# A change to a kernel

A Trainium2 kernel in raw Bass. Each change is traced through the code before it is run; then its result is given, and at the end why.

## The inputs

From the reference program:

~~~python
D_MODEL = 1024
BATCH = 1
SEQ = 512
DEPTH = 1
D_MIX = D_MODEL
N_MIXERS = 4
GROUP_W = D_MIX // N_MIXERS
HEAD_DIM = 64
N_HEADS_G = GROUP_W // HEAD_DIM
SSD_STATE = 128
SSD_CONV = 4
SSD_CHUNK = 128
RWKV_DECAY_LORA = 32
RWKV_A_LORA = 32
RWKV_GATE_LORA = 64
RWKV_GN_EPS = 64e-5
GLA_DK = GROUP_W // 2
GLA_HEAD_K = GLA_DK // N_HEADS_G
GLA_GATE_LORA = 16
GLA_GATE_TAU = 16.0
GLA_CHUNK = 64
MLSTM_CONV = 4
MLSTM_CHUNK = 64
N_EXPERTS = 32
TOP_K = 4
D_EXPERT = D_MODEL
SWIGLU_LIMIT = 7.0
SWIGLU_ALPHA = 1.702
EXPERT_BLOCK = 128
PLE_DIM = 256
DEEPNORM_ALPHA = (2 * DEPTH) ** 0.25
DEEPNORM_BETA = (8 * DEPTH) ** -0.25
LN_EPS = 1e-5
NORM_EPS = 1e-5
SSD_SPLITS = (GROUP_W, GROUP_W, SSD_STATE, SSD_STATE, N_HEADS_G)
RWKV_SPLITS = (GROUP_W, GROUP_W, GROUP_W, RWKV_DECAY_LORA, RWKV_A_LORA, RWKV_GATE_LORA)
GLA_SPLITS = (GLA_DK, GLA_DK, GROUP_W, GLA_GATE_LORA, GROUP_W)
MLSTM_SPLITS = (GROUP_W, GROUP_W, GROUP_W, N_HEADS_G, N_HEADS_G, GROUP_W)
DEPTH_2 = 2
def setup_inputs(seed=0):
    out = dict(first_inputs(seed))
    for name, value in second_inputs(seed + 1).items():
        if name != "x":
            out[name + "_2"] = value
    return out
def setup_inputs(seed=0):
    import zlib
    import numpy as np
    out = dict(_drawn_inputs(seed))
    spreads = {}
    factors = {'mlstm_i_b': 8.0,
     'da_lambda_2': 3.295,
     'da_norm_g_2': 21.443,
     'hg_lb_fwd_2': 8.0,
     'hg_lb_bwd_2': 8.0,
     'hg_norm_g_2': 29.585,
     'conv_b_2': 6.618,
     'mem_2': 3.163,
     'w_mem_kv_2': 3.192}
    for name, (base, spread) in spreads.items():
        noise = np.random.default_rng([zlib.crc32(name.encode()), seed]).standard_normal(out[name].shape)
        drawn = base * np.exp(spread * noise) if base else spread * noise
        out[name] = __import__('jax').numpy.asarray(drawn.astype(out[name].dtype))
    for name, factor in factors.items():
        out[name] = (out[name] * factor).astype(out[name].dtype)
    return out
~~~

## The kernel

This version passes the check below. Parts that the changes do not touch are left out, as marked.

~~~python
from contextlib import ExitStack, contextmanager
import numpy as np
import concourse.bass as bass
from concourse import mybir
F32 = mybir.dt.float32
I32 = mybir.dt.int32
F32R = mybir.dt.float32r
ALU = mybir.AluOpType
ACT = mybir.ActivationFunctionType
AX = mybir.AxisListType
P = 128
S = 512
NT = S // P
D = 1024
# ... lines 15 to 17 left out
FF = 2816
FT = FF // P
# ... lines 20 to 46 left out
def constants():
# ... lines 48 to 59 left out
    quad = (s // 4 == t // 4) & (s <= t)
# ... lines 61 to 138 left out
def stage(nc, *names):
    with ExitStack() as ctx:
        sems = [ctx.enter_context(nc.semaphore(n)) for n in names]
# ... lines 142 to 146 left out
def lasting(nc, *names):
    with ExitStack() as ctx:
        sems = [ctx.enter_context(nc.semaphore(n)) for n in names]
# ... lines 150 to 167 left out
        self.spare, self.last_square, self.ahead = None, None, None
    def sb(self, ctx, name, shape, dtype=F32):
        self.made += 1
        return ctx.enter_context(self.nc.sbuf_tensor(f"{name}_{self.made}", shape, dtype))
# ... lines 172 to 194 left out
def split(K, x, high, low):
    nc = K.nc
    with stage(nc, "high_ready", "low_ready") as (block, high_ready, low_ready):
        @block.scalar
        def _(act):
            for k in range(x.shape[1]):
                nc.scalar.activation(high[:, k, :], x[:, k, :], ACT.Copy).then_inc(high_ready, 1)
        @block.vector
        def _(dve):
            for k in range(x.shape[1]):
                dve.wait_ge(high_ready, k + 1)
                nc.vector.tensor_tensor(low[:, k, :], x[:, k, :], high[:, k, :], ALU.subtract).then_inc(low_ready, 1)
def project(K, w, n_tiles, kt, high, low, n, out, residual=None, alpha=1.0, ring=4):
# ... lines 208 to 210 left out
    with ExitStack() as ctx:
        raw = K.sb(ctx, "w_raw", [P, ring, kt * P])
# ... lines 213 to 215 left out
        with stage(nc, *[f"loaded{r}" for r in range(ring)], "high_ready", "low_ready", "product", "taken") as (block, *sems):
            loaded, (high_ready, low_ready, product, taken) = sems[:ring], sems[ring:]
            @block.sync
            def _(sp):
                for r in range(ring):
                    sp.dma_start(raw[:, r, :], w[r]).then_inc(loaded[r], 16)
                if rounds > 1:
                    with sp.Fori(1, rounds) as i:
                        for r in range(ring):
                            sp.wait_ge(low_ready, (i - 1) * ring + (r + 1))
                            sp.dma_start(raw[:, r, :], w[bass.ds(i * ring + r, 1), :, :].rearrange("a p k -> (a p) k")).then_inc(loaded[r], 16)
            @block.scalar
            def _(act):
                def round_of(i, first):
                    for r in range(ring):
# ... lines 231 to 233 left out
                        nc.scalar.activation(wh[:, r, :], raw[:, r, :], ACT.Copy).then_inc(high_ready, 1)
# ... lines 235 to 239 left out
            def _(dve):
# ... lines 241 to 249 left out
                def round_of(i, first):
                    for r in range(ring):
                        dve.wait_ge(high_ready, i * ring + (r + 1))
                        nc.vector.tensor_tensor(wl[:, r, :], raw[:, r, :], wh[:, r, :], ALU.subtract).then_inc(low_ready, 1)
# ... lines 254 to 263 left out
            def _(pe):
                def round_of(i, first):
                    for r in range(ring):
                        pe.wait_ge(high_ready, i * ring + (r + 1))
# ... lines 268 to 273 left out
                        pe.wait_ge(low_ready, i * ring + (r + 1))
# ... lines 275 to 283 left out
def parts_of(K, x, n=S):
# ... lines 285 to 294 left out
        self.K, self.x, self.m, self.mu, self.var, self.sq = K, x, m, mu, var, sq
# ... lines 296 to 305 left out
        self.K.nc.tensor.matmul(self.mu, weight, total, start=True, stop=True).then_inc(self.shift, 1)
# ... lines 307 to 327 left out
def quarter_sums(K, out, sq, weight=None, stop=False):
# ... lines 329 to 332 left out
class Norm:
    def __init__(self, K, x, gain, bias, mu, spare, sq, root, sems, idle, high=None, low=None):
        self.idle = idle
        self.K, self.x, self.gain, self.bias, self.mu, self.spare, self.sq = K, x, gain, bias, mu, spare, sq
        self.root, self.high, self.low = root, high, low
        (self.mean_ready, self.centred, self.squared, self.var_ready, self.root_ready, self.inverse, self.spread,
         self.scaled, self.biased, self.high_ready, self.low_ready) = sems
# ... lines 340 to 355 left out
        nc, K = self.K.nc, self.K
# ... lines 357 to 388 left out
        nc, K = self.K.nc, self.K
# ... lines 390 to 404 left out
    def act_results(self, act):
        nc = self.K.nc
        for j in range(DT):
# ... lines 408 to 410 left out
            else:
                nc.scalar.activation(self.high[:, j, :], self.x[:, j, :], ACT.Identity, bias=self.bias(j)).then_inc(self.high_ready, 1)
    def act_bias(self, act, j):
        act.wait_ge(self.low_ready, j + 1)
        self.K.nc.scalar.activation(self.x[:, j, :], self.x[:, j, :], ACT.Identity, bias=self.bias(j)).then_inc(self.biased, 1)
    def dve(self, dve, mean_made):
        nc, K, x = self.K.nc, self.K, self.x
# ... lines 418 to 439 left out
    def dve_results(self, dve, centre=None):
        nc, x = self.K.nc, self.x
        dve.wait_ge(self.spread, 1)
        def low_part(j):
            dve.wait_ge(self.high_ready, j + 1)
            nc.vector.scalar_tensor_tensor(self.low[:, j, :], x[:, j, :], self.bias(j), self.high[:, j, :], ALU.add, ALU.subtract).then_inc(self.low_ready, 1)
# ... lines 446 to 510 left out
class MemoryTiles:
    def __init__(self, K, a, mem, raw, wh, wl, out):
        self.nc, self.a, self.mem, self.raw, self.wh, self.wl, self.out = K.nc, a, mem, raw, wh, wl, out
        self.high, self.low, self.count = K.mem_parts[:, 0, :, :], K.mem_parts[:, 1, :, :], 2 * MEM_TILES
    def signals(self, sems):
        self.mem_in, self.split_h, self.split_l = sems[0:3]
        self.loaded, (self.w_high, self.w_low, self.product, self.taken), self.stored = sems[3:5], sems[5:9], sems[9:11]
    def sync_mem(self, sp):
        sp.dma_start(self.mem, self.a["mem_2"]).then_inc(self.mem_in, 16)
    def sync_load(self, sp, t):
        if t >= 2:
            sp.wait_ge(self.w_low, t - 1)
        sp.dma_start(self.raw[t % 2][:, :], self.a["w_mem_kv_2"][t // MEM_TILES][t % MEM_TILES]).then_inc(self.loaded[t % 2], 16)
# ... lines 524 to 546 left out
    def scalar_mem(self, act):
        act.wait_ge(self.mem_in, 16)
        self.nc.scalar.activation(self.high, self.mem, ACT.Copy).then_inc(self.split_h, 1)
    def scalar_high(self, act, t):
# ... lines 551 to 553 left out
        self.nc.scalar.activation(self.wh[t % 2][:, :], self.raw[t % 2][:, :], ACT.Copy).then_inc(self.w_high, 1)
# ... lines 555 to 564 left out
    def vector_low(self, dve, t):
# ... lines 566 to 568 left out
        self.nc.vector.tensor_tensor(self.wl[t % 2][:, :], self.raw[t % 2][:, :], self.wh[t % 2][:, :], ALU.subtract).then_inc(self.w_low, 1)
# ... lines 570 to 1151 left out
def opening(K, a, x, y, U, lora, gate_up, g, bonus, e):
# ... lines 1153 to 1161 left out
    with ExitStack() as c1:
        high = K.sb(c1, "x_high", [P, DT, S], F32R)
        low = K.sb(c1, "x_low", [P, DT, S], F32R)
        raw = K.sb(c1, "w_raw", [P, 2, D])
# ... lines 1166 to 1191 left out
        py, pz, pzt = ([G[:, 2 * f + i, :].rearrange("p (g t) -> p g t", t=64) for i in range(2)] for f in range(3))
# ... lines 1193 to 1215 left out
        with stage(nc, *names) as (block, *sems):
# ... lines 1217 to 1224 left out
            def _(sp):
                sp.dma_start(x[:, 0:4, :], a["x"][:, 0:4, :]).then_inc(x_in0, 16)
                sp.dma_start(raw[:, 0, :], a["w_in"][IN_ORDER[0]]).then_inc(loaded[0], 16)
                sp.dma_start(x[:, 4:8, :], a["x"][:, 4:8, :]).then_inc(x_in1, 16)
                sp.dma_start(raw[:, 1, :], a["w_in"][IN_ORDER[1]]).then_inc(loaded[1], 16)
# ... lines 1230 to 1233 left out
                for n in range(2, U_TILES):
# ... lines 1235 to 1237 left out
                    sp.wait_ge(low_ready, n - 1)
                    sp.dma_start(raw[:, n % 2, :], a["w_in"][IN_ORDER[n]]).then_inc(loaded[n % 2], 16)
                sp.wait_ge(const_in, 64)
            @block.tensor
            def _(pe):
                def tile(n, half=None):
                    o = W[:, n % 2, :]
                    ks = range(DT) if half is None else range(4 * half, 4 * half + 4)
                    if not half:
                        pe.wait_ge(high_ready, n + 1)
# ... lines 1248 to 1255 left out
                    if not half:
                        pe.wait_ge(low_ready, n + 1)
# ... lines 1258 to 1447 left out
            def _(act):
# ... lines 1449 to 1452 left out
                def high_part(n):
                    act.wait_ge(loaded[n % 2], 16 * (n // 2) + 16)
                    if n >= 2:
                        act.wait_ge(product, n - 1)
                    nc.scalar.activation(wh[:, n % 2, :], raw[:, n % 2, :], ACT.Copy).then_inc(high_ready, 1)
# ... lines 1458 to 1567 left out
            def _(dve):
# ... lines 1569 to 1572 left out
                def low_part(n):
                    dve.wait_ge(high_ready, n + 1)
                    nc.vector.tensor_tensor(wl[:, n % 2, :], raw[:, n % 2, :], wh[:, n % 2, :], ALU.subtract).then_inc(low_ready, 1)
# ... lines 1576 to 1792 left out
def arrival(K, a, x, y, gates, kept, saved, gain, bias):
    nc = K.nc
    with ExitStack() as ctx:
        high = K.sb(ctx, "y_high", [P, DT, S], F32R)
        low = K.sb(ctx, "y_low", [P, DT, S], F32R)
        raw = K.sb(ctx, "w_raw", [P, 3, D])
# ... lines 1799 to 1829 left out
        with stage(nc, *names, *NORM_SEMS) as (block, *sems):
# ... lines 1831 to 1840 left out
            def _(sp):
                def weights(n):
                    if n >= 3:
                        sp.wait_ge(w_split_l, n - 2)
                    sp.dma_start(raw[:, n % 3, :], a["w_out"][n]).then_inc(loaded[n % 3], 16)
# ... lines 1846 to 1924 left out
            def _(act):
                def high_part(n):
                    act.wait_ge(loaded[n % 3], 16 * (n // 3) + 16)
                    if n >= 2:
                        act.wait_ge(product, n - 1)
                    nc.scalar.activation(wh[:, n % 2, :], raw[:, n % 3, :], ACT.Copy).then_inc(w_split_h, 1)
# ... lines 1931 to 1947 left out
            def _(dve):
                step = Own(dve, own)
                def low_part(n):
# ... lines 1951 to 1954 left out
                    nc.vector.tensor_tensor(wl[:, n % 2, :], raw[:, n % 3, :], wh[:, n % 2, :], ALU.subtract).then_inc(w_split_l, 1)
                for k in range(DT):
                    dve.wait_ge(y_split_h, k + 1)
                    nc.vector.tensor_tensor(low[:, k, :], y[:, k, :], high[:, k, :], ALU.subtract).then_inc(y_split_l, 1)
                    if k == 1:
                        dve.wait_ge(loaded[0], 16)
                        nc.vector.tensor_copy(wh[:, 0, :], raw[:, 0, :]).then_inc(first_split_h, 1)
# ... lines 1962 to 2001 left out
CW = 2048
SLOTS = P
AHEAD = 2
HELD, RAW = 6, 8
# ... lines 2006 to 2008 left out
PAIRS = 6
FEW, WIDE = 2 * PAIRS, EXPERTS - 2 * PAIRS
UNITS = WIDE + PAIRS
# ... lines 2012 to 2031 left out
def mixture(K, a, x, place_y, gates, kept, saved, gain, shift):
# ... lines 2033 to 2035 left out
    with ExitStack() as ctx:
# ... lines 2037 to 2059 left out
        with ExitStack() as held:
# ... lines 2061 to 2079 left out
            raw = K.sb(held, "raw", [P, HELD, CW])
# ... lines 2081 to 2095 left out
        before = y[:, 0, P:2 * P - EXPERTS].rearrange("p (j e) -> p j e", j=NT - 1)
# ... lines 2097 to 2101 left out
        late = sg[:, 0:P].rearrange("p (j e) -> p j e", j=NT)
        with stage(nc, *[f"loaded{r}" for r in range(RAW)], *[f"more_loaded{r}" for r in range(2 * PARTS)], "pair_gates", "first_mask", "first_placed", "first_high", "picked", "rank_made", "ranks_ready", "order_made", "order_ready", "back_made", "back_ready", "late_mixed", "mask_ready", "placed", "few_ready", "number_ready", "g_high", "copied", "gates_turned",
# ... lines 2104 to 2135 left out
            def _(sp):
# ... lines 2137 to 2173 left out
                sp.wait_ge(used, (UNITS - 1) * CHUNKS + 8)
                for n in range(3):
                    ple.sync_gate(sp, n)
                sp.wait_ge(scattered, (UNITS + PAIRS) * 16)
# ... lines 2178 to 2181 left out
            def _(pool):
# ... lines 2183 to 2238 left out
                pool.wait_ge(scattered, (UNITS + PAIRS) * 16)
# ... lines 2240 to 2392 left out
            def _(act):
                def high_part(n, m):
                    piece, arrived, count = slot_of(n, m)
                    act.wait_ge(arrived, count)
                    if m >= PARTS:
                        act.wait_ge(used, n.at * CHUNKS + (m - PARTS + 1))
                    elif n.behind:
                        act.wait_ge(used, n.at * CHUNKS + ((5, 6, 11, 12)[m] - CHUNKS))
                    elif not n.first:
                        act.wait_ge(used, n.at * CHUNKS + (m - PARTS + 1))
                    nc.scalar.activation(wh[:, m % PARTS, :], piece, ACT.Copy).then_inc(w_high, 1)
# ... lines 2404 to 2474 left out
            def _(dve):
# ... lines 2476 to 2611 left out
                nc.vector.tensor_tensor(late, place, room.unsqueeze(1).to_broadcast([P, NT, EXPERTS]), ALU.is_ge).then_inc(late_ready, 1)
                dve.wait_ge(late_ready, 1)
                nc.vector.tensor_tensor(late, late, ranked, ALU.mult).then_inc(late_ready, 1)
# ... lines 2615 to 2637 left out
                dve.wait_ge(used, UNITS * CHUNKS)
# ... lines 2639 to 2641 left out
class RestOfExperts:
    def __init__(self, K, ctx, sems, over, over_ready, x_in, w, bias, late, out, pu, pd):
        self.nc, self.over, self.over_ready, self.x_in, self.w, self.bias, self.late, self.out, self.pd = K.nc, over, over_ready, x_in, w, bias, late, out, pd
        self.pg, self.pv = pu[:, 0:2, :], pu[:, 2:4, :]
        (self.ones_ready, self.x_loaded, self.loaded, self.up, self.clipped, self.sigmoid, self.value, self.glu, self.down, self.added) = sems
# ... lines 2647 to 2661 left out
    def sync(self, sp, used):
        with self.some(sp):
            sp.wait_ge(used, UNITS * CHUNKS)
            sp.dma_start(self.x[:, :, :], self.x_in).then_inc(self.x_loaded, 16)
            with sp.Fori(0, EXPERTS) as e:
                sp.wait_ge(self.added, e * DT + 2)
                sp.dma_start(self.gate[:, :], self.late[bass.ds(e, 1), :].to_broadcast([P, S])).then_inc(self.loaded, 16)
# ... lines 2669 to 2675 left out
    def tensor(self, pe, y_ready):
        nc, wt = self.nc, self.wt
        with self.some(pe):
            pe.wait_ge(y_ready, UNITS * 2)
# ... lines 2680 to 2712 left out
    def vector(self, dve, used):
        nc, gt, vl, value = self.nc, self.gt, self.vl, self.value
        with self.some(dve):
            dve.wait_ge(used, UNITS * CHUNKS)
# ... lines 2717 to 2742 left out
class Embedding:
    def __init__(self, K, ctx, sems, a, x, gain, bias, acc, bank, mu, spare):
        self.K, self.nc, self.a, self.x, self.acc, self.bank = K, K.nc, a, x, acc, bank
        with ExitStack() as held:
            self.raw = K.sb(held, "w_raw", [P, 3, D])
# ... lines 2748 to 2762 left out
        self.y_in, self.loaded = sems[:NT], sems[NT:NT + 3]
# ... lines 2764 to 2771 left out
    def sync_gate(self, sp, n):
        if n >= 3:
            sp.wait_ge(self.w_split_l, n - 2)
        sp.dma_start(self.raw[:, n % 3, :], self.a["ple_gate_w"][n]).then_inc(self.loaded[n % 3], 16)
# ... lines 2776 to 2779 left out
        K, nc, x, norm, acc, bank = self.K, self.nc, self.x, self.norm, self.acc, self.bank
# ... lines 2781 to 2841 left out
    def scalar(self, act):
        nc, acc, norm = self.nc, self.acc, self.norm
        def high_part(n):
            act.wait_ge(self.loaded[n % 3], 16 * (n // 3) + 16)
            if n >= 2:
                act.wait_ge(self.product, n - 1)
            nc.scalar.activation(self.wh[:, n % 2, :], self.raw[:, n % 3, :], ACT.Copy).then_inc(self.w_split_h, 1)
        for t in range(DT):
            act.wait_ge(self.e_made, t + 1)
            nc.scalar.activation(self.e[:, t, :], acc[t % 2], ACT.Copy).then_inc(self.e_taken, 1)
            if t in (2, 5):
                high_part(t // 3)
# ... lines 2854 to 2856 left out
        for n in range(DT):
# ... lines 2858 to 2861 left out
            if n + 2 < DT:
                high_part(n + 2)
# ... lines 2864 to 2871 left out
    def vector(self, dve):
        nc, x, high, low, g = self.nc, self.x, self.high, self.low, self.g
        def low_part(n):
            dve.wait_ge(self.w_split_h, n + 1)
            nc.vector.tensor_tensor(self.wl[:, n % 2, :], self.raw[:, n % 3, :], self.wh[:, n % 2, :], ALU.subtract).then_inc(self.w_split_l, 1)
# ... lines 2877 to 2898 left out
def first_block(K, a, x, outer):
    nc = K.nc
    with ExitStack() as ctx:
# ... lines 2902 to 2904 left out
        with ExitStack() as c2:
# ... lines 2906 to 2913 left out
            U = K.sb(c2, "U", [P, U_TILES, S])
            K.first = K.sb(c2, "first", [P, FIRST_W])
            gate_up = K.sb(c2, "gate_up", [P, P])
            lora = K.sb(c2, "lora", [P, 256])
            g = K.sb(c2, "g", [P, 2, S])
            bonus = K.sb(c2, "bonus", [P, 2, S])
            e = K.sb(c2, "gla_decay", [P, 2, S])
# ... lines 2921 to 2925 left out
            arrival(K, a, x, y, gates, kept, saved, lambda t: K.col("ln1_g", t), lambda t: K.col("ln1_b", t))
            K.mu = K.ps(outer, "x_mu", [P, S])
            mixture(K, a, x, y, gates, kept, saved, lambda t: K.col("ln2_g", t), lambda t: K.col("ln2_b", t))
# ... lines 2929 to 2934 stand in the diff
QUADS = ["hff", "hfb", "hq", "sums", "z0", "z1", "z2", "att", "vt", "hout", "dq", "dk", "dv"]
TILE_AT = [16, 17, 18, 19, 12, 13, 14, 15, 24, 25, 26, 27, 20, 21, 22, 23] + list(range(12)) + [32, 33, 34, 28, 29, 30, 31, 35]
NTILE = 36
T_FF, T_Q, T_I, T_FB, T_DQ, T_DK, T_DV, T_MX, T_G = 0, 4, 8, 12, 16, 20, 24, 28, 31
OUT_UNITS = [(t, f) for f in (0, 1) for t in range(4)] + [(t, f) for t in range(4, 8) for f in (0, 1)]
def mixers(K, a, layer, x, cs, sn, gain, bias):
    nc = K.nc
    lam_init = 0.8 - 0.6 * float(np.exp(-0.3 * layer))
    share = 1.0 - lam_init
    with ExitStack() as ctx:
        with ExitStack() as c0:
            high = K.sb(c0, "x_high", [P, DT, S], F32R)
            low = K.sb(c0, "x_low", [P, DT, S], F32R)
            raw = K.sb(c0, "w_raw", [P, 3, D])
            wh = K.sb(c0, "w_high", [P, FIRST_TILES, D], F32R)
            wl = K.sb(c0, "w_low", [P, 2, D], F32R)
        with ExitStack() as c1:
# ... lines 2952 to 2956 left out
            quad = {}
            late = {}
            for name in QUADS:
                with ExitStack() as c2:
                    if name == "dq":
                        late["da_parts"] = K.sb(c2, "da_parts", [P, 2, H, S], F32R)
                    if name == "sums":
# ... lines 2964 to 2969 stand in the diff
            ends = K.sb(c1, "ends", [P, H, NT])
            lb = K.sb(c1, "lb", [P, 3, 2, H])
            eps = K.sb(c1, "eps", [P, 2])
# ... lines 2973 to 2983 left out
            kk = [quad["hff"], quad["hfb"]]
            q, b, att, vt, hout = quad["hq"], quad["sums"], quad["att"], quad["vt"], quad["hout"]
            z = [quad["z0"], quad["z1"], quad["z2"]]
            dq, dk, dv = quad["dq"], quad["dk"], quad["dv"]
            dvt, hgate, mx, dout = quad["hff"], quad["hfb"], quad["hq"], quad["sums"]
            prob, mem_kv, mout = quad["z0"], quad["vt"], quad["z1"]
            hsq, hsd, dsq = quad["z1"], quad["z2"][:, 0, :], quad["z2"][:, 0:2, :]
            dsd = quad["z2"][:, 2, :].rearrange("p (h t) -> p h t", t=P)
            xsq = [quad["z0"], quad["z1"]]
            dparts = late["da_parts"]
# ... lines 2994 to 3001 stand in the diff
            mvt = attt[:, 1024:2048].rearrange("p (t c) -> p t c", t=2)
            kv_k = mem_kv[:, 0:2, :].rearrange("p a (h m) -> p (a h) m", m=MEM)
            kv_v = mem_kv[:, 2:4, :].rearrange("p a (h m) -> p (a h) m", m=MEM)
# ... lines 3005 to 3018 left out
            def unit_width(n):
                return D if n < NTILE else 6 * P
            def raw_of(n):
                return ahead[n][0] if n < given else raw[:, n % 3, 0:unit_width(n)]
            def high_of(n):
                return ahead[n][1] if n < given else wh[:, n % 3, 0:unit_width(n)]
# ... lines 3025 to 3037 left out
            names = ["loaded0", "loaded1", "loaded2", "mem_in", "high_ready", "low_ready", "product", "taken", "lam_prod", "lam_sum",
# ... lines 3039 to 3046 left out
            with stage(nc, *names) as (block, *sems):
                (loaded0, loaded1, loaded2, mem_in, high_ready, low_ready, product, taken, lam_prod, lam_sum,
# ... lines 3049 to 3059 left out
                x_low = norm.low_ready
# ... lines 3061 to 3064 left out
                def _(sp):
                    if given:
                        sp.dma_start(raw[:, 0, :], a["w_in_2"][layer][TILE_AT[3]]).then_inc(loaded[0], 16)
                        sp.dma_start(raw[:, 1, :], a["w_in_2"][layer][TILE_AT[4]]).then_inc(loaded[1], 16)
                        sp.dma_start(raw[:, 2, :], a["w_in_2"][layer][TILE_AT[5]]).then_inc(loaded[2], 16)
                    for n in range(2 * given, NTILE + len(OUT_UNITS)):
                        if n >= 3:
                            sp.wait_ge(low_ready, n - 2)
                        if n >= NTILE:
                            t, f = OUT_UNITS[n - NTILE]
                            src = a["w_out_2"][layer][t][:, f * 6 * P:(f + 1) * 6 * P]
                        else:
                            src = a["w_in_2"][layer][TILE_AT[n]]
                        sp.dma_start(raw[:, n % 3, 0:unit_width(n)], src).then_inc(loaded[n % 3], 16)
                        if n == 1 and layer == 0:
                            sp.dma_start(pos[:, :], a["positions_2"].to_broadcast([P, S])).then_inc(positions_in, 16)
# ... lines 3081 to 3089 stand in the diff
                    if given:
                        pool.wait_ge(low_ready, given)
                    nc.gpsimd.memset(att[:, :, :], 0.0).then_inc(cleared, 1)
                    pool.wait_ge(chunk_done, 4)
                    nc.gpsimd.memset(att[:, :, :], 0.0).then_inc(cleared, 1)
                @block.tensor
                def _(pe):
                    def room_for(n):
                        if n >= 31:
                            pe.wait_ge(taken, n)
                        elif n >= 2:
                            pe.wait_ge(taken, n - 1)
                    def tile(n, half=None):
                        o = bank_of(n)
                        ks = range(DT) if half is None else range(4 * half, 4 * half + 4)
                        if not half:
                            pe.wait_ge(high_ready, n + 1 - given)
# ... lines 3107 to 3111 left out
                        if not half:
                            pe.wait_ge(low_ready, n + 1)
# ... lines 3114 to 3118 left out
                    def first_tiles():
                        for k in range(DT):
                            c = slice(k * P, (k + 1) * P)
                            pe.wait_ge(norm.high_ready, k + 1)
                            for n in range(FIRST_TILES):
                                if k == 0 and n >= given:
                                    pe.wait_ge(high_ready, n + 1)
                                nc.tensor.matmul(bank_of(n), high_of(n)[:, c], high[:, k, :], start=(k == 0), stop=False)
                            pe.wait_ge(x_low, k + 1)
                            for n in range(FIRST_TILES):
                                nc.tensor.matmul(bank_of(n), high_of(n)[:, c], low[:, k, :], start=False, stop=False)
                        for n in range(FIRST_TILES):
                            pe.wait_ge(low_ready, n + 1)
# ... lines 3132 to 3285 left out
                    def turn_mem(t):
# ... lines 3287 to 3289 left out
                        else:
                            pe.wait_ge(mem_in, 16)
# ... lines 3292 to 3297 left out
                    def d_means(heads):
                        pe.wait_ge(d_squared, heads[-1] + 1)
                        if heads[0] == 0:
                            pe.wait_ge(taken, NTILE)
# ... lines 3302 to 3313 left out
                    def out_unit(i, between=None):
                        n = NTILE + i
                        t, f = OUT_UNITS[i]
                        o = L[:, t % 4, :]
                        pe.wait_ge(high_ready, n + 1 - given)
                        if f == 0:
# ... lines 3320 to 3323 left out
                            elif t in (0, 2):
# ... lines 3325 to 3335 left out
                        pe.wait_ge(low_ready, n + 1)
# ... lines 3337 to 3340 left out
                    def mem_scores(n):
                        h, j = steps[n]
                        if j == 0:
                            pe.wait_ge(taken, (30, 30, 31, NTILE)[h])
                        if n == 0:
                            pe.wait_ge(mem_in, 16)
# ... lines 3347 to 3368 left out
                    if layer:
# ... lines 3370 to 3375 left out
                    for n in range(FIRST_TILES, 10):
# ... lines 3377 to 3465 left out
                    for i in range(4, len(OUT_UNITS)):
                        if i == len(OUT_UNITS) - 3:
                            early.pe_shift(pe, dv[:, 0, :])
                        out_unit(i, squares if i == len(OUT_UNITS) - 1 else None)
                    early.pe_offset(pe, 7)
                @block.scalar
                def _(act):
                    def high_part(n):
                        act.wait_ge(loaded[n % 3], 16 * ((n - given) // 3) + 16)
                        if n >= 3:
                            act.wait_ge(product, n - 2)
                        nc.scalar.activation(high_of(n), raw_of(n), ACT.Copy).then_inc(high_ready, 1)
                    def next_part(u):
                        n = NTILE + len(OUT_UNITS) + u
                        act.wait_ge(loaded[n % 3], 16 * ((n - given) // 3) + 16)
                        nc.scalar.activation(next_high[u], next_raw[u], ACT.Copy)
                    def take(n):
                        act.wait_ge(product, n + 1)
                        func = ACT.Sigmoid if n < T_Q else ACT.Copy
                        scale = 0.125 if T_DQ <= n < T_DK else P ** -0.5 if T_MX <= n < T_G or n == NTILE - 1 else 1.0
                        nc.scalar.activation(destination[n], bank_of(n), func, scale=scale).then_inc(taken, 1)
                    def after(n):
                        take(n)
                        high_part(n + 3)
# ... lines 3490 to 3572 left out
                    if layer:
# ... lines 3574 to 3577 left out
                    for n in range(given, FIRST_TILES):
                        high_part(n)
# ... lines 3580 to 3586 left out
                    if layer == 0:
# ... lines 3588 to 3699 left out
                    high_part(NTILE + 3)
# ... lines 3701 to 3705 left out
                    high_part(NTILE + 4)
                    act.wait_ge(d_normed, H)
                    y_high(dout[:, 3, :], 11)
                    for i in range(5, len(OUT_UNITS)):
                        high_part(NTILE + i)
                    early.act_warm(act)
                    for j in (0, 1):
                        early.act_square(act, j)
                    next_part(0)
                    next_part(1)
# ... lines 3716 to 3721 stand in the diff
                def _(dve):
                    step = Own(dve, own)
                    def low_part(n):
                        if n >= given:
                            dve.wait_ge(high_ready, n + 1 - given)
                        if n >= 2:
                            dve.wait_ge(product, n - 1)
                        nc.vector.tensor_tensor(wl[:, n % 2, 0:unit_width(n)], raw_of(n), high_of(n), ALU.subtract).then_inc(low_ready, 1)
# ... lines 3730 to 3744 left out
                    def clamp(d):
# ... lines 3746 to 3751 left out
                        if layer:
# ... lines 3753 to 3844 left out
                    def rope(i):
                        o = (dq if i < 4 else dk)[:, i % 4, :]
                        if i == 0 and layer == 0:
# ... lines 3848 to 3875 left out
                    def h_norm(h):
                        dve.wait_ge(h_spread, h + 1)
                        nc.vector.scalar_tensor_tensor(hout[:, h, :], hout[:, h, :], K.col("hg_norm_g_2", layer), L[:, h, :], ALU.mult, ALU.mult).then_inc(h_normed, 1)
# ... lines 3879 to 3886 left out
                    def d_norm(h):
                        dve.wait_ge(d_spread, h + 1)
                        spread = acc[:, 0, :] if h < 3 else X1[:, :]
                        nc.vector.scalar_tensor_tensor(dout[:, h, :], dout[:, h, :], K.col("da_norm_g_2", layer), spread, ALU.mult, ALU.mult).then_inc(d_normed, 1)
# ... lines 3891 to 3893 left out
                    def out_take(t):
                        dve.wait_ge(product, NTILE + OUT_UNITS.index((t, 1)) + 1)
                        dve.wait_ge(norm.biased, t + 1)
                        nc.vector.scalar_tensor_tensor(x[:, t, :], x[:, t, :], ALPHA2, L[:, t % 4, :], ALU.mult, ALU.add).then_inc(w_taken, 1)
                    lf = K.col("da_lambda_2", 4 * layer, 64, 4).rearrange("p (a b) -> p a b", b=2)
# ... lines 3899 to 3903 left out
                    if layer:
# ... lines 3905 to 3909 left out
                    if layer == 0:
# ... lines 3911 to 3914 left out
                    if layer == 0:
                        rope_turns()
                    low_part(3)
                    if layer == 0:
                        rope_rest()
                    low_part(4)
                    if layer == 0:
# ... lines 3922 to 4024 left out
                    for n in range(16):
# ... lines 4026 to 4048 left out
                        if n == 14:
# ... lines 4050 to 4052 left out
                            low_part(NTILE + 2)
                    d_recip(1)
                    low_part(NTILE + 3)
# ... lines 4056 to 4059 left out
                    low_part(NTILE + 4)
                    d_norm(3)
                    y_low(dout[:, 3, :], 11, 11)
                    for i in range(5, len(OUT_UNITS)):
                        low_part(NTILE + i)
                        if i == len(OUT_UNITS) - 2:
# ... lines 4066 to 4070 left out
                        elif OUT_UNITS[i - 1][1]:
                            out_take(OUT_UNITS[i - 1][0])
                            early.add(dve, dv[:, 0, :], OUT_UNITS[i - 1][0], w_taken)
                    for t in range(2, 6):
                        early.dve_centre(dve, t)
                    for t in (6, 7):
                        dve.wait_ge(product, NTILE + OUT_UNITS.index((t, 1)) + 1)
                        early.dve_take(dve, t, L[:, t % 4, :])
            K.last_square = kk[1][:, 3, :]
            K.ahead = list(zip(next_raw, next_high))
def feed_forward(K, a, layer, x, gain, bias):
    nc = K.nc
    w_up, w_down = a["w_up_2"][layer], a["w_down_2"][layer]
    wcol, bcol = COLS["conv_w_2"][0] + 3 * 2 * FT * layer, COLS["conv_b_2"][0] + 2 * FT * layer
    PART = FT // 2
    UP = 2 * FT
    UNITS = UP + 2 * DT
    with ExitStack() as ctx:
# ... lines 4089 to 4092 left out
        hh = K.sb(ctx, "h_high", [P, FT, S], F32R)
        hl = K.sb(ctx, "h_low", [P, FT, S], F32R)
        raw = K.sb(ctx, "w_raw", [P, 3, PART * P])
        whs = K.sb(ctx, "w_high", [P, 2 * D + PART * P], F32R)
        wl = K.sb(ctx, "w_low", [P, 2, PART * P], F32R)
        with ExitStack() as c1:
            next_cv = K.sb(c1, "ahead", [P, 2, D], F32R)
# ... lines 4100 to 4104 left out
        with stage(nc, "loaded0", "loaded1", "loaded2", "high_ready", "low_ready", "product", "centre", "sides", "silu", "full", "done",
                   "done_low", "taken", *EARLY_SEMS, *NORM_SEMS) as (block, *sems):
            loaded = sems[:3]
            high_ready, low_ready, product, centre, sides, silu, full, done, done_low, taken = sems[3:13]
            norm = Norm(K, x, gain, bias, K.mu[:, :], K.spare[:, :], None, cv[:, 0, 0:P], sems[13 + len(EARLY_SEMS):], ps[:, 0, 0, :], high, low)
            early = Early(K, x, 7, K.mu[:, :], K.spare[:, :], lambda j: sq[:, j, :], sems[13:13 + len(EARLY_SEMS)])
            ahead = K.ahead
            next_high = [next_cv[:, 0, :], next_cv[:, 1, :], whs[:, PART * P:PART * P + D]]
            following = FIRST_TILES if layer == 0 else 0
# ... lines 4114 to 4129 stand in the diff
                    elif u < UP:
                        src = w_up[u // 2][:, u % 2 * DT * P:(u % 2 + 1) * DT * P]
                    else:
                        t, f = (u - UP) // 2, u % 2
                        src = w_down[t][:, f * PART * P:(f + 1) * PART * P]
                    sp.dma_start(raw[:, u % 3, 0:width(u)], src).then_inc(loaded[u % 3], 16)
            @block.tensor
            def _(pe):
                def up_low(u):
                    o = ps[:, u // 2 % 2, u % 2, :]
                    pe.wait_ge(low_ready, u + 1)
                    for k in range(DT):
                        c = slice(k * P, (k + 1) * P)
                        mm = nc.tensor.matmul(o, wl[:, u % 2, c], high[:, k, :], start=False, stop=(k == DT - 1))
                    mm.then_inc(product, 1)
                def first_up():
# ... lines 4146 to 4163 stand in the diff
                        nc.tensor.matmul(o, wh(u)[:, c], low[:, k, :], start=False, stop=False)
                    up_low(u)
                def down(t, f, between=None):
                    u, o = UP + 2 * t + f, acc[:, t % 2, :]
                    if t >= 2 and f == 0:
# ... lines 4169 to 4175 stand in the diff
                        nc.tensor.matmul(o, wh(u)[:, c], hl[:, f * PART + k, :], start=False, stop=False)
                    if between is not None:
                        between()
                    pe.wait_ge(low_ready, u + 1)
# ... lines 4180 to 4184 left out
                    early.pe_shift(pe, total[:, :])
                def squares():
                    early.pe_start(pe)
                    for j in range(DT - 1):
# ... lines 4189 to 4195 stand in the diff
                    down(t, 1, squares if t == DT - 1 else None)
                early.pe_offset(pe, DT - 1)
# ... lines 4198 to 4212 stand in the diff
                def middle(n, g):
                    act.wait_ge(product, 2 * n + g + 1)
                    o = n + FT * g
                    nc.scalar.activation(cv[:, g, :], ps[:, n % 2, g, :], ACT.Identity, bias=K.cols[:, bcol + o:bcol + o + 1],
                                         scale=K.cols[:, wcol + 2 * FT + o:wcol + 2 * FT + o + 1]).then_inc(centre, 1)
# ... lines 4218 to 4227 stand in the diff
                    act.wait_ge(sides, n * 4 + 4)
                    nc.scalar.activation(sg[:, :], cv[:, 0, :], ACT.Silu).then_inc(silu, 1)
                    act.wait_ge(full, n + 1)
                    nc.scalar.activation(hh[:, n, :], sg[:, :], ACT.Copy).then_inc(done, 1)
                for u in range(UP + 2, UNITS):
                    high_part(u)
                early.act_warm(act)
                for i in range(following - 1):
                    next_part(i)
                for j in range(DT - 1):
                    early.act_square(act, j)
                if following:
                    next_part(2)
                early.act_square(act, DT - 1)
# ... lines 4242 to 4249 stand in the diff
                def left(n, g):
                    dve.wait_ge(centre, 2 * n + g + 1)
                    o = wcol + n + FT * g
                    nc.vector.scalar_tensor_tensor(cv[:, g, 1:S], ps[:, n % 2, g, 0:S - 1], K.cols[:, o:o + 1], cv[:, g, 1:S],
                                                   ALU.mult, ALU.add).then_inc(sides, 1)
                def right(n, g):
                    dve.wait_ge(sides, 4 * n + 2 * g + 1)
                    o = wcol + 4 * FT + n + FT * g
                    nc.vector.scalar_tensor_tensor(cv[:, g, 0:S - 1], ps[:, n % 2, g, 1:S], K.cols[:, o:o + 1], cv[:, g, 0:S - 1],
                                                   ALU.mult, ALU.add).then_inc(sides, 1)
                def take(t):
                    dve.wait_ge(product, UP + 2 * t + 2)
# ... lines 4262 to 4266 left out
                for n in range(FT):
# ... lines 4268 to 4280 left out
                for t in range(DT):
                    if t:
                        low_part(UP + 2 * t)
                        take(t - 1)
                        low_part(UP + 2 * t + 1)
# ... lines 4286 to 4289 left out
                dve.wait_ge(product, UNITS)
                early.dve_take(dve, DT - 1, acc[:, (DT - 1) % 2, :])
        K.last_square = sq[:, DT - 1, :]
        K.ahead = [(raw[:, i, 0:D], next_high[i]) for i in range(FIRST_TILES)]
def second_block(K, a, x, out):
    with ExitStack() as ctx:
        cs = K.sb(ctx, "cs", [P, S])
        sn = K.sb(ctx, "sn", [P, S])
        K.spare = K.ps(ctx, "x_var", [P, S])
        for layer in range(2):
            first = (lambda t: K.col("ln_in_g_2", t), lambda t: K.col("ln_in_b_2", t))
            later = (lambda t: K.col("ln2_g_2", t), lambda t: K.col("ln2_b_2", t))
            mixers(K, a, layer, x, cs, sn, *(later if layer else first))
            feed_forward(K, a, layer, x, lambda t: K.col("ln1_g_2", 8 * layer + t), lambda t: K.col("ln1_b_2", 8 * layer + t))
# ... lines 4304 to 4311 left out
def lay_out(i):
    i = {k: np.asarray(v) for k, v in i.items()}
    rw = i["router_w"][0]
    return {
# ... lines 4316 to 4328 left out
        "w_up_2": np.ascontiguousarray(i["w_up_2"].reshape(2, DT, P, 2, FT, P).transpose(0, 4, 2, 3, 1, 5)).reshape(2, FT, P, 2 * D),
# ... lines 4330 to 4346 left out
        K = Kit(nc, const, cols)
        K.mem_parts = mem_parts
# ... lines 4349 to 4361 left out
~~~

## The check

Each version is built for the chip and then run in the instruction-level simulator with its race detector on. The run must end, and the outputs must be finite and agree with the reference within bounds. A version can fail by a data race, a semaphore race, a deadlock, NaN or inf, wrong values, a read of memory that it has not written, or a refusal by the build. The simulator fills memory that was never written with NaN and refuses most reads of bytes that still belong to an earlier tile.

## Change 1, to the kernel above

~~~diff
--- before.py
+++ after.py
@@ -2929,6 +2929,7 @@
         c1.close()
 MIX_TILES = 12
 FIRST_TILES = 3
+FIRST_UNITS = 4
 TWO_PI_HI = 6.28125
 TWO_PI_LO = float(2 * np.pi - 6.28125)
 ROUND = 1.5 * 2.0 ** 23
@@ -2964,6 +2965,8 @@
                         late["ahead_0"] = K.sb(c2, "ahead", [P, 2, D], F32R)
                     if name == "z0":
                         late["ahead_1"] = K.sb(c2, "ahead", [P, 2, D], F32R)
+                    if name == "z2":
+                        late["ahead_2"] = K.sb(c2, "ahead", [P, D], F32R)
                     if name == "dv":
                         late["positions"] = K.sb(c2, "positions", [P, S], I32)
                 quad[name] = K.sb(c1, name, [P, H, S])
@@ -2994,8 +2997,8 @@
             ahead, given = K.ahead, 0 if K.ahead is None else FIRST_TILES
             queries = quad["hq"][:, :, :].rearrange("p h s -> p (h s)")
             totals = quad["sums"][:, :, :].rearrange("p h s -> p (h s)")
-            next_raw = [queries[:, 0:D], queries[:, D:2 * D], totals[:, 0:D]]
-            next_high = [late["ahead_0"][:, 1, :], late["ahead_1"][:, 0, :], late["ahead_1"][:, 1, :]]
+            next_raw = [queries[:, 0:D], queries[:, D:2 * D], totals[:, 0:D], quad["z1"][:, 2:4, :].rearrange("p h s -> p (h s)")]
+            next_high = [late["ahead_0"][:, 1, :], late["ahead_1"][:, 0, :], late["ahead_1"][:, 1, :], late["ahead_2"][:, :]]
             pos, angle, turns = late["positions"], dk[:, 0, :], dk[:, 1, :]
             attt = att[:, :, :].rearrange("p h s -> p (h s)")
             pT = attt[:, 0:1024].rearrange("p (a t q) -> p a t q", a=2, q=P)
@@ -3081,9 +3084,9 @@
                         if n == T_MX + 3:
                             sp.wait_ge(chunk_done, 8)
                             sp.dma_start(mem_kv[:, :, :].rearrange("p h (a m) -> p (h a) m", m=MEM), a["mem_kv"][layer]).then_inc(mem_in, 16)
-                    for u in range(FIRST_TILES):
+                    for u in range(FIRST_UNITS):
                         n = NTILE + len(OUT_UNITS) + u
-                        sp.wait_ge(low_ready, n - 2)
+                        sp.wait_ge(low_ready, min(n - 2, NTILE + len(OUT_UNITS)))
                         sp.dma_start(next_raw[u], a["w_up_2"][layer][u // 2][:, u % 2 * D:(u % 2 + 1) * D]).then_inc(loaded[n % 3], 16)
                 @block.gpsimd
                 def _(pool):
@@ -3716,6 +3719,7 @@
                     for j in range(2, 6):
                         early.act_square(act, j)
                     next_part(2)
+                    next_part(3)
                     for j in (6, 7):
                         early.act_square(act, j)
                 @block.vector
@@ -4114,16 +4118,18 @@
             def width(u):
                 return DT * P if u < UP or u >= UNITS else PART * P
             def raw_of(u):
-                return ahead[u][0] if u < FIRST_TILES else raw[:, u % 3, 0:width(u)]
+                return ahead[u][0] if u < FIRST_UNITS else raw[:, u % 3, 0:width(u)]
             def wh(u):
-                if u < FIRST_TILES:
+                if u < FIRST_UNITS:
                     return ahead[u][1]
                 at = u % 3 * D if u < UP else (2 * D, 0)[u % 2]
                 return whs[:, at:at + width(u)]
+            def landed(u):
+                return 16 * (u // 3 - (1 if u % 3 == 0 else 0))
             @block.sync
             def _(sp):
-                for u in range(FIRST_TILES, UNITS + following):
-                    if u >= 6:
+                for u in range(FIRST_UNITS, UNITS + following):
+                    if u >= FIRST_UNITS + 3:
                         sp.wait_ge(low_ready, u - 2)
                     if u >= UNITS:
                         src = a["w_in_2"][layer + 1][TILE_AT[u - UNITS]]
@@ -4146,18 +4152,18 @@
                     for k in range(DT):
                         c = slice(k * P, (k + 1) * P)
                         pe.wait_ge(norm.high_ready, k + 1)
-                        for u in range(FIRST_TILES):
+                        for u in range(FIRST_UNITS):
                             nc.tensor.matmul(ps[:, u // 2 % 2, u % 2, :], wh(u)[:, c], high[:, k, :], start=(k == 0), stop=False)
                         pe.wait_ge(norm.low_ready, k + 1)
-                        for u in range(FIRST_TILES):
+                        for u in range(FIRST_UNITS):
                             nc.tensor.matmul(ps[:, u // 2 % 2, u % 2, :], wh(u)[:, c], low[:, k, :], start=False, stop=False)
-                    for u in range(FIRST_TILES):
+                    for u in range(FIRST_UNITS):
                         up_low(u)
                 def up(n, g):
                     u, o = 2 * n + g, ps[:, n % 2, g, :]
                     if n >= 2 and g == 0:
                         pe.wait_ge(sides, 4 * (n - 1))
-                    pe.wait_ge(high_ready, u + 1 - FIRST_TILES)
+                    pe.wait_ge(high_ready, u + 1 - FIRST_UNITS)
                     for k in range(DT):
                         c = slice(k * P, (k + 1) * P)
                         nc.tensor.matmul(o, wh(u)[:, c], high[:, k, :], start=(k == 0), stop=False)
@@ -4169,7 +4175,7 @@
                         pe.wait_ge(taken, t - 1)
                     if t == 0:
                         pe.wait_ge(done_low, (f + 1) * PART)
-                    pe.wait_ge(high_ready, u + 1 - FIRST_TILES)
+                    pe.wait_ge(high_ready, u + 1 - FIRST_UNITS)
                     for k in range(PART):
                         c = slice(k * P, (k + 1) * P)
                         nc.tensor.matmul(o, wh(u)[:, c], hh[:, f * PART + k, :], start=(f == 0 and k == 0), stop=False)
@@ -4189,7 +4195,7 @@
                         early.pe_square(pe, j)
                 norm.pe_early(pe, K.last_square, sg[:, :])
                 first_up()
-                for u in range(FIRST_TILES, UP):
+                for u in range(FIRST_UNITS, UP):
                     up(u // 2, u % 2)
                 for t in range(DT):
                     down(t, 0, shift if t == DT - 1 else None)
@@ -4198,15 +4204,15 @@
             @block.scalar
             def _(act):
                 def high_part(u):
-                    act.wait_ge(loaded[u % 3], 16 * (u // 3))
+                    act.wait_ge(loaded[u % 3], landed(u))
                     if u > UP:
                         act.wait_ge(product, u - 1)
-                    else:
+                    elif u >= FIRST_UNITS + 3:
                         act.wait_ge(product, u - 2)
                     nc.scalar.activation(wh(u), raw_of(u), ACT.Copy).then_inc(high_ready, 1)
                 def next_part(i):
                     u = UNITS + i
-                    act.wait_ge(loaded[u % 3], 16 * (u // 3))
+                    act.wait_ge(loaded[u % 3], landed(u))
                     if i == 2:
                         act.wait_ge(product, UNITS - 1)
                     nc.scalar.activation(next_high[i], raw[:, u % 3, 0:D], ACT.Copy)
@@ -4218,10 +4224,12 @@
                 norm.act_early(act, sg[:, :])
                 norm.act_results(act)
                 for n in range(FT):
-                    if n < FT - 1:
+                    if n == 0:
+                        high_part(FIRST_UNITS)
+                    elif 1 < n < FT - 1:
                         high_part(2 * n + 3)
                     middle(n, 0)
-                    high_part(2 * n + 4 if n < FT - 1 else UP + 1)
+                    high_part(FIRST_UNITS + 1 if n == 0 else 2 * n + 4 if n < FT - 1 else UP + 1)
                     middle(n, 1)
                     if n < DT:
                         norm.act_bias(act, n)
@@ -4242,8 +4250,8 @@
             @block.vector
             def _(dve):
                 def low_part(u):
-                    if u >= FIRST_TILES:
-                        dve.wait_ge(high_ready, u + 1 - FIRST_TILES)
+                    if u >= FIRST_UNITS:
+                        dve.wait_ge(high_ready, u + 1 - FIRST_UNITS)
                     if u >= 2:
                         dve.wait_ge(product, u - 1)
                     nc.vector.tensor_tensor(wl[:, u % 2, 0:width(u)], raw_of(u), wh(u), ALU.subtract).then_inc(low_ready, 1)
~~~

### Trace

**Step 1. The hunks in order.**
- `FIRST_UNITS = 4` is a new module constant. `FIRST_TILES = 3` stays.
- `late["ahead_2"]`, [P, D] F32R, is opened in `c2` before `z2`.
- `next_raw` gains `z1[:, 2:4]` and `next_high` gains `ahead_2`.
- `mixers` sync: four preloads instead of three, with the wait clamped by `min(n - 2, 52)`. The semaphore is `loaded[n % 3]`.
- `mixers` scalar: `next_part(3)` comes after `next_part(2)`.
- `feed_forward`: `raw_of` and `wh` use four given units, `landed(u)` is new, and the sync loop starts at 4 with a wait from u = 7.
- `first_up` runs four units into `ps`; `up` and `down` subtract 4 from `high_ready`.
- `high_part` and `next_part` use `landed`, and the product wait starts at u = 7.
- The scalar loop order changes for n = 0 and n = 1. `low_part` subtracts 4.

**Step 2. The memory of `ahead_2`.** `c2` closes before `quad[name] = K.sb(c1, ...)`, so `ahead_2` lies over `z2[:, 0:2, :]`: 4 KiB under an 8 KiB tile, with no growth. Does a late user of `z2` collide? `hsd` and `dsq` lie there. They are norm scratch, used before the last output units. `next_part(3)` comes after `high_part(51)` on ScalarE, which waits `product` >= 49, past those matmuls. `dsd` is `z2[:, 2, :]`, outside the range.

**Step 3. The memory of `z1[:, 2:4]`.** `xsq` names `z0` and `z1`, and `act_square` for 6 and 7 follows `next_part(3)`. Do those squares overwrite the raw weights that `low_part(3)` reads later? `K.last_square = kk[1][:, 3, :]` puts square 7 in `hfb`. Also, the passing `next_part(1)` and `next_part(2)` leave `ahead_1` over `z0`, to be read in the next stage. Both lines point to the squares being in `kk`, though the lambda is left out. `mout` is also `z1`; its reader lines are left out, but the load waits `low_ready` >= 52, the last low part. Where `feed_forward` places its tiles relative to `z1` and `z2` is partly left out (lines 4089 to 4092), so no finding rests on that.

**Step 4. The preload waits.** `NTILE + len(OUT_UNITS)` is 36 + 16 = 52.
- u = 0: n = 52, wait 50, `loaded[1]`.
- u = 1: n = 53, wait 51, `loaded[2]`.
- u = 2: n = 54, wait 52, `loaded[0]`.
- u = 3: n = 55, wait min(53, 52) = 52, `loaded[1]`.

Low parts run from 0 to 51, so 52 is reachable and the clamp avoids a hang. The destinations are distinct.

**Step 5. One semaphore, two loads.** Units u = 0 and u = 3 both increment `loaded[1]`. Can both be in flight when ScalarE waits for the first?

For layer 0, `given` is 0. Loads on `loaded[1]` are n = 1, 4, ..., 52, eighteen of them, ending at 288; n = 55 ends at 304. `next_part(0)` executes `act.wait_ge(loaded[n % 3], 16 * ((n - given) // 3) + 16)` = 16 * 17 + 16 = 288. `next_part(3)` waits 16 * 18 + 16 = 304. The numbers are those intended.

Now the order. SP issues n = 52 once `low_ready` is 50 and n = 55 once it is 52. `low_part(51)` needs `high_part(51)`, which waits for n = 51 on `loaded[0]`. It needs nothing of n = 52. `next_part(0)` follows `early.act_warm` and two squares on ScalarE. SP has no wait on `next_part(0)`, which increments nothing at all, nor on `loaded[1]`. So n = 55 can be issued before n = 52 has landed and before the 288 wait is met.

In the old ring this could not happen: for n = 54 the wait of 52 meant low part 51, hence high part 51, hence that its `loaded[0]` wait had passed. The same holds for n = 52 behind n = 49 and n = 53 behind n = 50. The fourth load breaks that rule, because its predecessor on `loaded[1]` is n = 52, which has no low part in this stage.

**Step 6. Does queue order close it?** The Trainium skill's DMA page says that completion is not FIFO per issuing engine, and that when two DMAs in flight share one semaphore, a wait for the first can pass on early increments of the second. It asks for one semaphore per in-flight slot. With, say, 14 increments of n = 52 and 2 of n = 55, the count reads 288 while part of `queries[:, 0:D]` has not landed, and `next_part(0)` reads it. The 288 wait can therefore be met by different increments. Layer 1 repeats this: `given` = 3, wait 16 * (49 // 3) + 16 = 272, which is n = 4 to 52, seventeen loads, with n = 55 again beside n = 52.

**Step 7. `landed` in `feed_forward`.** Loads start at u = 4. u = 4 gives 16 on `loaded[1]`, u = 5 gives 16 on `loaded[2]`, and u = 6 gives 16 * (2 - 1) = 16 on `loaded[0]`. u = 7 gives 32, u = 9 gives 32, and u = 60 gives 16 * 19 = 304, which matches u = 6, 9, ..., 60, nineteen loads. u = 7 waits `low_ready` 5, so low part 4 has released raw slot 1 and its `loaded[1]` wait has passed. The counts agree.

**Step 8. High parts and their slots.** The order is n = 0: 4 and 5; n = 1: 6; n = 2: 7 and 8; n = 20: 43 and 44; n = 21: 45. Each appears once, in sequence. Units 4, 5 and 6 are the first in `whs` at D, 2D and 0, so no product wait is owed. u = 7 waits `product` 5, meaning unit 4 is consumed. `high_ready` for u is u - 3, as every reader has it.

**Step 9. PE and deadlock.** `first_up` puts u = 3 in `ps[:, 1, 1, :]`, while `norm` idles on `ps[:, 0, 0, :]`. `up_low(3)` needs `low_ready` 4; `low_part(3)` needs `product` 2, given by `up_low(1)`. ScalarE at n = 0 needs only loads and products 1 and 2. No cycle shows in the printed lines; the vector loop body is left out. `K.ahead` from `feed_forward` still has three items, which agrees with `given`.

**Step 10. Weighing.** The ring arithmetic of `feed_forward` holds. The fault is the pair n = 52 and n = 55 on `loaded[1]`, unordered with the ScalarE wait in `next_part(0)`. It does not depend on left-out code and is met in layer 0 before `feed_forward` starts. Stale weights would be its consequence, but the wait itself is the first thing a race detector should report. The forecast is a semaphore race; the remaining doubt is whether the detector treats loads from one queue as ordered.

Verdict before the run: it fails with a semaphore race (chance of passing: 17 in 100).

### Result

The version failed with a semaphore race.

~~~text
SemaphoreRace: SP (I-9835) increments semaphore 101:loaded1 from 288 to 304 and is not ordered after Activation (I-13291)'s wait for it >= 288, which can be met by SP (I-9829) (incremented it to 288) and also by this update: on hardware the wait may pass after either.
~~~

## Trying a fix

Step 5 found this: `101:loaded1` is `loaded[1]`, I-9829 is the load n = 52 (to 288), I-9835 the load n = 55 (to 304), and I-13291 is the wait of `next_part(0)`. The repair must order n = 55 after n = 52's increments; SP can wait for those itself.

~~~diff
--- before.py
+++ after.py
@@ -3088,4 +3088,5 @@
                         n = NTILE + len(OUT_UNITS) + u
                         sp.wait_ge(low_ready, min(n - 2, NTILE + len(OUT_UNITS)))
+                        sp.wait_ge(loaded[n % 3], 16 * ((n - given) // 3))
                         sp.dma_start(next_raw[u], a["w_up_2"][layer][u // 2][:, u % 2 * D:(u % 2 + 1) * D]).then_inc(loaded[n % 3], 16)
                 @block.gpsimd
~~~

For n = 55 the new wait is 288 in layer 0 and 272 in layer 1, exactly the loads through n = 52, so the last increment follows every increment that `next_part(0)` counts. For n = 52 to 54 it asks only for loads already consumed. SP waits on no engine through it, so no cycle arises. The remaining risk is a hidden overlap of `z1` or `z2` with tiles of `feed_forward` whose placement is left out. Chance of passing: 77 in 100.

The patched version passed the check.

The run confirms that the wait of SP on `loaded[n % 3]` closes the race; the patched version was not run on a chip. It cures the fault, giving up having n = 52 and n = 55 in flight together; for u = 0 to 2 the wait is redundant. "The repair must order n = 55 after n = 52's increments" is too strong: with a semaphore of its own, which `next_part(3)` would wait for, the load n = 55 would need no order after n = 52.

## Why change 1 failed

The rule comes from the message and the Trainium skill's DMA page: a wait must not be reachable through an increment that is ordered neither after that wait nor after the increments it counts. With three preloads, each predecessor on the same semaphore had a low part, and the SP wait on `low_ready` proved its wait had passed.

A chip would be exposed too: the page reports stale data when two DMAs in flight share a semaphore. `next_part(0)` could then copy weights that have not landed (not run).

The trace in hindsight. Steps 5 and 6 decided it, and both hold. A sentence of step 9 is false: it says that ScalarE at n = 0 needs only loads and products 1 and 2, but the printed body of that iteration also calls `norm.act_bias(act, n)`, which waits for the norm's `low_ready`, and then waits for `sides` >= 4 and `full` >= 1. The forecast does not rest on it.

Step 2's claim about `hsd` and `dsq` users and step 3's placing of the squares rest on left-out lines; step 9 leaves the vector loop open. The result settles step 10's doubt: the checker does not treat two loads from SP as ordered against another engine's wait. The patched version keeps the `z1` and `z2` placements, so they pass in the simulator.

To carry over. When a load is added to a ring of DMA semaphores, check that its issue is ordered after the wait for the previous load on the same semaphore, or after the increments which that wait counts; a wait on some other progress counter serves only if it implies one of the two.
